# A change to a kernel

A Trainium2 kernel in raw Bass. Each change is traced through the code before it is run; then its result is given, and at the end why.

## The inputs

From the reference program:

~~~python
D_MODEL = 1024
BATCH = 1
SEQ = 512
DEPTH = 2
PLE_DIM = 256
ROPE_THETA = 500000.0
MAX_POS_OFFSET = 4096
A_HEAD_DIM = 64
A_HEADS = D_MODEL // (2 * A_HEAD_DIM)
A_ROT = A_HEAD_DIM // 4
A_PATTERNS = ((128, 1), (512, 4), (2048, 16))
B_HEADS = D_MODEL // 128
B_Q_LORA = 3 * D_MODEL // 8
B_KV_LORA = D_MODEL // 4
B_NOPE = 64
B_ROPE = 32
B_V = 64
C_HEAD_DIM = 64
C_HEADS = D_MODEL // (2 * C_HEAD_DIM)
C_ROT = C_HEAD_DIM // 4
D_FF = 256 * math.ceil(8 * D_MODEL / 3 / 256)
CONV_WIDTH = 3
Q_BLOCK = 128
LN_EPS = 1e-5
RMS_EPS = 1e-6
NEG_INF = -1e30
N_AB = (DEPTH + 1) // 2
N_C = DEPTH // 2
ALPHA = (2 * DEPTH) ** 0.25
BETA = (8 * DEPTH) ** -0.25
A_WIDTH = A_HEADS * A_HEAD_DIM
AB_IN = 3 * A_WIDTH + B_Q_LORA + B_KV_LORA + B_ROPE
AB_MIX = A_WIDTH + B_HEADS * B_V
C_QK = C_HEADS * 2 * C_HEAD_DIM
C_MIX = C_HEADS * 2 * C_HEAD_DIM
N_BRANCH = 4
BRANCH_WIDTH = D_MODEL // N_BRANCH
HEAD_DIM = 64
NSA_HEADS = BRANCH_WIDTH // HEAD_DIM
NSA_CMP_LEN = 32
def setup_inputs(seed=0):
    out = dict(first_inputs(seed))
    for name, value in second_inputs(seed + 1).items():
        if name != "x":
            out[name + "_2"] = value
    return out
def setup_inputs(seed=0):
    import zlib
    import numpy as np
    out = dict(_drawn_inputs(seed))
    spreads = {}
    factors = {'ab_q_norm': 8.0,
     'ab_kv_norm': 8.0,
     'c_subln': 8.0,
     'ffn_conv_b': 7.645,
     'cmp_pos_2': 5.358,
     'cmp_b1_2': 21.996,
     'cmp_b2_2': 8.0}
    for name, (base, spread) in spreads.items():
        noise = np.random.default_rng([zlib.crc32(name.encode()), seed]).standard_normal(out[name].shape)
        drawn = base * np.exp(spread * noise) if base else spread * noise
        out[name] = __import__('jax').numpy.asarray(drawn.astype(out[name].dtype))
    for name, factor in factors.items():
        out[name] = (out[name] * factor).astype(out[name].dtype)
    return out
~~~

## The kernel

This version passes the check below. Parts that the changes do not touch are left out, as marked.

~~~python
import math
from contextlib import ExitStack
import numpy as np
import concourse.bass as bass
from concourse import mybir
F32 = mybir.dt.float32
F32R = mybir.dt.float32r
BF16 = mybir.dt.bfloat16
I32 = mybir.dt.int32
ALU = mybir.AluOpType
ACT = mybir.ActivationFunctionType
AX_X = mybir.AxisListType.X
P = 128
S = 512
# ... lines 15 to 18 left out
HD = 64
# ... lines 20 to 86 left out
for _name, _width in [
    ("ident", P), ("ones", P), ("log_count", ST * S), ("cmp_bias", S), ("tri", P), ("cos2", S), ("sin2", S),
# ... lines 89 to 98 left out
def weight_stream(a):
# ... lines 100 to 105 left out
    for n, key in enumerate(BLOCKS):
        kind, at = key[0], key[1:]
# ... lines 108 to 126 left out
        elif kind == "vC":
            half, i = divmod(at[0], 4)
            put(n, _tile(w_qkv[256 * i:256 * i + 256, 2048 + S * half:2048 + S * half + S]))
# ... lines 130 to 135 left out
        elif kind == "down":
            layer, half, i = at
            put(n, _tile(a["ffn_w_down"][layer][256 * i:256 * i + 256, S * half:S * half + S]))
# ... lines 139 to 150 left out
        else:
            nq, kv, ng, pool, conv, fox, ff, gate, merge = np.split(a["w_in_2"][at[0]], split2[:-1], axis=1)
# ... lines 153 to 165 left out
            elif kind == "fq":
                w = fox[:, P * at[1]:P * at[1] + P]
            elif kind == "fk":
                w = fox[:, 256 + P * at[1]:256 + P * at[1] + P]
            elif kind == "fv":
                w = fox[S * at[1]:S * at[1] + S, 512:768]
# ... lines 172 to 195 left out
    for row in range(4):
# ... lines 197 to 212 left out
        for row, of_q, of_k in ((0, (1, 0, 0), (0, 0, 1)), (1, (0, 1, 0), (0, 0, 1)), (2, (0, 0, 1), (-1, 0, 0)),
                                (3, (0, 0, 1), (0, -1, 0))):
# ... lines 215 to 218 left out
def table_pack():
# ... lines 220 to 222 left out
    put("ident", np.eye(P, dtype=np.float32))
# ... lines 224 to 231 left out
    half = HD // 8
    inv = np.float32(ROPE_THETA) ** (-np.arange(half, dtype=np.float32) / np.float32(half))
    full = np.zeros(P, np.float32)
    for lo in (0, HD):
        full[lo:lo + 2 * half] = np.concatenate([-inv, inv])
# ... lines 237 to 258 left out
            made[64 * (g % 2):64 * (g % 2) + 64, l, 192 + 64 * (g // 2):256 + 64 * (g // 2)] = a["pool_w_2"][l, g]
    return made.reshape(P, -1)
def host_layout(a):
    cmp_pos = a["cmp_pos_2"].transpose(1, 3, 0, 2).reshape(P, DEPTH * CMP_LEN)
    b2v = np.broadcast_to(a["cmp_b2_2"][:, 1].reshape(1, -1), (P, DEPTH * HD))
    c = np.ascontiguousarray
    return {
        "weights": weight_stream(a),
        "x_t": c(_tile(c(a["x"][0].T))),
        "p_t": c(np.concatenate([_tile(c(a["p"][l, 0].T)) for l in range(DEPTH)], 1)),
        "positions": c(np.broadcast_to(a["positions"], (P, S))),
        "columns": column_pack(a),
        "tables": table_pack(),
        "small_w": small_weights(a),
        "cmp_pos": c(cmp_pos),
        "b2v": c(b2v),
        "lam": c(np.broadcast_to(a["c_lambda"].reshape(1, -1), (P, 4 * HD))),
    }
def attention_units():
    units = [("A", j) for j in range(A_HEADS // 2)] + [("B", j) for j in range(B_HEADS // 2)]
    units += [("C", h) for h in range(C_HEADS)]
    for layer in range(DEPTH):
        units += [(kind, layer, j) for j in range(2) for kind in ("slc", "win")]
        units += [("fox", layer, j) for j in range(2)]
    return units
def group_of(u):
    return ("nsa",) + u[1:] if u[0] in ("slc", "win") else u
UNITS = attention_units()
TURNS = [(u, i) for u in UNITS for i in range(ST)]
TURN_AT = {key: n for n, key in enumerate(TURNS)}
GROUPS = list(dict.fromkeys(group_of(u) for u in UNITS))
GROUP_AT = {u: GROUPS.index(group_of(u)) for u in UNITS}
def rope_jobs():
    jobs = [("kpe",)] + [("qkA", t) for t in range(8)] + [("qB", r) for r in range(2)]
    jobs += [("qkC", t) for t in C_ORDER]
    for layer in range(DEPTH):
        jobs += [(kind, layer) for kind in ("kskw", "nq0", "nq1", "kc")]
    return jobs
ROPES = rope_jobs()
# ... lines 298 to 303 stand in the diff
SWAP_B = [(i + 16) % 32 for i in range(32)]
TWO_PI = (6.28125, _c2, 2 * math.pi - 6.28125 - _c2)
X_PIECES = ((0, 1), (1, 2), (2, 4), (4, 6), (6, 8))
WARM = 4
EARLY = 4
CENTRED = (1, 3, 1, 3)
EARLY_RMS = (7, 7, 7)
AHEAD = 2
CONV_BANK = (0, 1, 2, 3, 0, 2)
PLE_BANK, GATE_BANK = (4, 6, 0, 1), (5, 7, 2, 3)
SQUARES_ODD = 6
C_AHEAD = 5
C_LATER = C_ORDER[C_AHEAD:]
C_SINGLE = 2 * len(C_LATER) + 2
SECOND_UPPER = ("ks", "kw", "fq0", "nq0", "fq1", "nq1", "fk0", "fk1")
FIRST_P_BANK = (0, 2, 1, 3)
ROUNDED = 7
GATE_ORDER = (2, 3, 4, 5, 0, 1, 6, 7)
def build(nc, dram, out):
    ctx = ExitStack()
    with ctx:
        def sb(name, shape, dt=F32):
            return ctx.enter_context(nc.sbuf_tensor(name, shape, dt))
        def sem(name):
            return ctx.enter_context(nc.semaphore(name))
        REGION = 134
        ring = sb("ring", [P, RING, BLK])
        w_both = sb("w_both", [P, 2, RING, BLK], F32R)
        w_parts = [w_both[:, 0], w_both[:, 1]]
        x = sb("x", [P, KD, S])
        region_at = nc.sbuf_base
        region = sb("region", [P, REGION * KB])
        cols = sb("cols", [P, NCOLS])
        tabs = sb("tabs", [P, TABS["log_count"]])
        rope_at = nc.sbuf_base
        rope_a = sb("rope_a", [P, 2, S])
        small_w = sb("small_w", [P, DEPTH * 320])
        cmp_pos = sb("cmp_pos", [P, DEPTH * CMP_LEN])
        b2v = sb("b2v", [P, DEPTH * HD])
        prob_at = nc.sbuf_base
        work = sb("work", [P, 6, S])
        prob, rope_tmp = work[:, 0:4, :], work[:, 4:6, :]
        std_at = nc.sbuf_base
        std = sb("std", [P, 2, S])
        rstd = sb("rstd", [P, 2, S])
        early_sum = rope_tmp[:, 0, :]
        unit = sb("unit", [P, 1])
        table_in = sb("table_in", [P, 2])
        negmax = sb("negmax", [P, 8])
        rowsum = sb("rowsum", [P, 8])
        rownorm = sb("rownorm", [P, 8])
        inverse_tmp = sb("inverse_tmp", [P, S // 32])
        drift_16, var_16, std_16 = (sb(name, [P, S // 32]) for name in ("drift_16", "var_16", "std_16"))
        cmp_negmax = sb("cmp_negmax", [P, 16])
# ... lines 358 to 363 stand in the diff
        def place(kb, *shape):
            at, n = int(kb * KB), int(np.prod(shape))
            assert at + n <= REGION * KB
            v = region[:, at:at + n]
            if len(shape) == 2:
                return v.rearrange("p (a b) -> p a b", a=shape[0])
            if len(shape) == 3:
                return v.rearrange("p (a b c) -> p a b c", a=shape[0], b=shape[1])
            if len(shape) == 4:
                return v.rearrange("p (a b c d) -> p a b c d", a=shape[0], b=shape[1], c=shape[2])
            return v
        def parts(name, kb, *shape, base=region_at):
            size = 4 * int(np.prod(shape))
            return [nc.alloc_sbuf_tensor_at(f"{name}_{part}", [P, *shape], F32R, offset=base + int(1024 * kb) + i * size)
                    for i, part in enumerate(("hi", "lo"))]
        def parts_at(name, kbs, *shape):
            return [nc.alloc_sbuf_tensor_at(f"{name}_{part}", [P, *shape], F32R, offset=region_at + 1024 * kb)
                    for kb, part in zip(kbs, ("hi", "lo"))]
        def col(name, i=0, rows=slice(0, P)):
            return cols[rows, COLS[name] + i:COLS[name] + i + 1]
        LATE_KB = REGION - (NTABS - TABS["cos2"]) / KB
        late = place(LATE_KB, NTABS - TABS["cos2"])
        def tab(name, width):
            if TABS[name] >= TABS["cos2"]:
                return late[:, TABS[name] - TABS["cos2"]:TABS[name] - TABS["cos2"] + width]
            return tabs[:, TABS[name]:TABS[name] + width]
        ident, ones = tab("ident", P), tab("ones", P)
        inv_count = tab("inv_count", 2 * S).rearrange("p (t s) -> p t s", t=2)
        moving = parts("moving", 0, KD, S)
        moving_c = parts("moving_c", 32, KD, S)
        z = place(32, KD, S)
        pt = [place(16, ST, S), place(24, ST, S)]
        pt_half = place(32, 2, 2, ST * 2 * P).rearrange("p h c (t q) -> p h c t q", t=ST)
        mix = place(48, KD, S)
        pos_raw, pos_f = mix[:, 0, :].bitcast(I32), mix[:, 1, :]
        lam_in = mix[:, 2, 0:4 * HD]
        masks_in = place(48 + 6, S + P)
        angle, rest = z[:, 0:2, :], z[:, 4:6, :]
        turns, half_sines, clipped = banks[:, 4:6, :], banks[:, 4:6, :], banks[:, 6:8, :]
# ... lines 403 to 442 left out
        decay_k, decay_q0 = parts("decay", 92, S)
# ... lines 444 to 505 left out
        constants_bf = sem("constants_bf")
# ... lines 507 to 559 left out
        for layer in range(DEPTH):
# ... lines 561 to 564 left out
            for key in ["kcvc", "small", "kskw", "vsvw", "blocks", "vc", "cmp_shift", "cmp_p", "decay", "cmp_pt", "pooled",
# ... lines 566 to 587 left out
        TOKENS = [slice(0, S // 2), slice(S // 2, S)]
# ... lines 589 to 600 left out
        def _(sp):
# ... lines 602 to 615 left out
            sp.dma_start(masks_in, dram["tables"][:, lo + ST * S:lo + ST * S + S + P]).then_inc(inputs_in, 16)
# ... lines 617 to 629 left out
        def _(pe):
# ... lines 631 to 719 left out
            def scores(u, i, q, k, extra, causal=False, in_parts=None):
# ... lines 721 to 734 left out
                for more in extra(u):
# ... lines 736 to 739 left out
            def heads_in_pairs(units, q, k, v, extra, causal=False, seed=None, between=None, last_rope=None,
# ... lines 741 to 743 left out
                def values(u, h, tiles):
                    g = GROUP_AT[u]
                    opens = not seed or u[0] == "fox"
# ... lines 747 to 766 left out
                for u, i in turns[:AHEAD]:
                    if second and i == 1:
                        second()
                    scores(u, i, q, k, extra, causal, in_parts)
# ... lines 771 to 776 left out
                def turn(u, i):
# ... lines 778 to 780 left out
                    for c in range(2):
                        pe.wait_ge(scaled, 2 * t + c + 1)
                        for kt in range(i + 1 if causal else ST):
                            mm = pe.transpose(psum[4 + c][:, kt * P:kt * P + P],
                                              prob_slot(u, t, c)[:, kt * P:kt * P + P], ident)
                    mm.then_inc(turned, 1)
                for first in range(0, len(turns), together):
                    group = range(first, first + together)
                    for n in group:
                        if n + AHEAD < len(turns):
                            scores(*turns[n + AHEAD], q, k, extra, causal, in_parts)
# ... lines 792 to 801 left out
            def sum_heads(g):
                if g:
                    pe.wait_ge(attended, GROUP_AT[("C", C_HEADS - 2)] + 1)
                for n in range(4 * g, 4 * g + 4):
                    rows = slice(32 * (n % 4), 32 * (n % 4) + 32)
# ... lines 807 to 809 left out
            def spread_heads(g):
# ... lines 811 to 813 left out
                for n in range(4 * g, 4 * g + 4):
                    rows = slice(32 * (n % 4), 32 * (n % 4) + 32)
                    if g:
                        pe.wait_ge(normed, T["normed"][("C", n - 4)])
                    pe.matmul(spread_bank(n), ident[rows, rows.start:rows.start + 1].broadcast_to([32, P]), rstd[rows, g, :],
                              start=True, stop=True).then_inc(c_spread, 1)
            def heads_blended(units, q, k, v, rhs, in_parts):
# ... lines 821 to 862 left out
                for n, (u, i) in enumerate(turns):
# ... lines 864 to 875 left out
                    for kt in range(ST):
                        mm = pe.transpose(c_turned_bank(n)[:, kt * P:kt * P + P], blend_slot(t, 0)[:, kt * P:kt * P + P], ident)
# ... lines 878 to 884 left out
                last_values(units[-1], 0, 2, slice(0, S - P))
                spread_heads(0)
                last_values(units[-1], 2, ST, slice(0, S - P))
                last_values(units[-1], 0, ST, slice(S - P, S))
# ... lines 889 to 929 left out
            def feed_forward(i):
# ... lines 931 to 936 left out
                def gate_and_up(it, par):
                    pe.wait_ge(hid_ready, 2 * it + (par + 1 + KF * layer))
                    for half in range(2):
                        b = n0 + 2 * par + half
                        half_of(4 * it + b, 0)
                        w = both(w_parts, np.s_[:, b % RING, :])
                        for k in range(KD):
# ... lines 944 to 946 left out
                            mm = passes(psum[2 * half + par][:], cols_of(w, k * P, P), moved(k), k == 0, k == KD - 1)
# ... lines 948 to 991 left out
            def project_p(layer, half):
                key = ("pleproj", layer, half)
# ... lines 994 to 1047 left out
            def mixer_b():
                pe.wait_ge(parts_ready, T["parts"][("lat", 4)])
                for i in range(3):
                    w = arrived(("qup", i))
                    for c in range(2):
                        n = 2 * i + c
                        if n >= 4:
                            pe.wait_ge(attended, GROUP_AT[("A", n - 2)] + 1)
                        for k in range(3):
                            if 3 * c + k == 4:
                                mm.then_inc(half_done, 1)
                                arrived(("qup", i), 1)
                            mm = passes(psum[n if n < 4 else n + 2][:], cols_of(w, (3 * c + k) * P, P), moved(k), k == 0, k == 2)
                    mm.then_inc(block_done, 1)
                w = arrived(("kvk", 0))
                for j in range(4):
                    if j == 2:
                        mm.then_inc(half_done, 1)
                        arrived(("kvk", 0), 1)
                    if j < 2:
                        pe.wait_ge(rope_freed, ROPE_AT[("qB", j)] + 1)
                    else:
                        pe.wait_ge(qb_stored, 2 * j - 2)
                    for k in range(2):
                        lo = j * 2 * P + k * P
                        mm = passes(psum[j][:], cols_of(w, lo, P), moved(3 + k), k == 0, k == 1)
                mm.then_inc(block_done, 1)
                pe.wait_ge(roped, ROPE_AT[("qB", 1)] + 1)
                pe.wait_ge(qb_stored, 8)
                values_b(0)
                values_b(1).then_inc(first_values, 1)
            def values_b(st):
                for k in range(2):
                    w = arrived(("kvv", 0), k)
                    mm = passes(psum[4 + st][:], cols_of(moved(3 + k), st * P, P), cols_of(w, k * S, S), k == 0, k == 1)
                    if (st, k) == (3, 0):
                        mm.then_inc(half_done, 1)
                return mm
            def heads_ab(kind):
# ... lines 1087 to 1093 stand in the diff
                half = lambda c: slice(HD * c, HD * c + HD)
                def q(u, c):
                    return qk_a[half(c), u[1], :] if u[0] == "A" else q_b[0:B_QK, 2 * u[1] + c, :]
                def k(u, c):
                    return qk_a[half(c), 4 + u[1], :] if u[0] == "A" else k_b[0:B_QK, 2 * u[1] + c, :]
                def v(u, t, c):
                    lo = HD * (2 * u[1] + c)
                    return v_ab[:, t, lo:lo + HD]
                def opened():
                    if kind == "A":
                        project_half(("qkA", 7), psum[7][:], moved, 0)
                    else:
                        values_b(3).then_inc(block_done, 1)
                        pe.wait_ge(v_stored, T["v"][("B", 1)])
                def before_second():
                    values_b(2)
                    pe.wait_ge(kb_stored, B_HEADS)
                def values_stored(n):
                    if n == 1:
                        pe.wait_ge(v_stored, T["v"][("B", 3)])
                def last_keys(n):
                    if n == 0:
                        project_half(("qkA", 7), psum[7][:], moved, 1)
                    elif n == 5:
                        pe.wait_ge(roped, ROPE_AT[("qkA", 7)] + 1)
                heads_in_pairs([u for u in UNITS if u[0] == kind], q, k, v, lambda u: [],
                               last_rope=("qkA", 6) if kind == "A" else None, opened=opened,
                               second=before_second if kind == "B" else None,
                               between=last_keys if kind == "A" else values_stored)
            def mixer_c():
                moved_c = lambda k: both(moving_c, np.s_[:, k, :])
                for half in range(2):
                    pe.wait_ge(x_ple, KD if half else KD - 2)
                    tokens_values([("vC", 4 * half + i) for i in range(4)], moved_c,
                                  [psum[4 * (1 - half) + i][:] for i in range(4)], S, 2, ready=("x", 1))
                for n, bank in enumerate((6, 7, 6)):
                    if n < 2:
                        pe.wait_ge(v_stored, T["v"][("C", n + 2)])
                    else:
                        pe.wait_ge(rope_freed, ROPE_AT[("qkC", C_ORDER[n - 2])] + 1)
                    project(("qkC", C_ORDER[n]), psum[bank][:], moved_c)
            def heads_c():
                half = lambda c: slice(HD * c, HD * c + HD)
                def parts_c(u, i):
                    return [[(c_upper[half(c), c_slot(t), :], c_lower[half(c), c_slot(t), :]) for t in (u[1], 8 + u[1])]
# ... lines 1139 to 1161 left out
            def turn_hidden(layer):
# ... lines 1163 to 1165 left out
                pe.matmul(turned, upper, ident[:, 0:2 * CMP_N], start=True, stop=False, skip_group_check=True)
                pe.matmul(turned, upper, ident[:, 2 * CMP_N:4 * CMP_N], start=False, stop=False, skip_group_check=True)
                pe.matmul(turned, lower, ident[:, 0:2 * CMP_N], start=False, stop=True,
                          skip_group_check=True).then_inc(hid_turned, 1)
            def tokens_first(layer):
                pe.wait_ge(stored, T["stored"][("gsig", layer)])
                for i in range(ST):
                    mm = pe.transpose(psum[6][:, i * P:i * P + P], gate_sig[:, i * P:i * P + P], ident)
                mm.then_inc(spread, 1)
                pe.wait_ge(prepared, T["prepared"][("vsvw", layer)])
                for i in range(ST):
                    mm = pe.transpose(psum[7][:, i * P:i * P + P], v_t[:, i * P:i * P + P], ident)
                mm.then_inc(spread, 1)
            def compressed_scores(layer):
# ... lines 1180 to 1182 left out
                for odd in range(2):
                    pe.matmul(psum[6 + odd][:, 0:2 * P], ident_bf[:], mask, start=True, stop=True)
                for i in range(ST):
                    for j in range(2):
                        lo = (2 * i + j) * CMP_N
                        for odd in range(2):
                            rows = slice(HD * odd, HD * odd + HD)
# ... lines 1190 to 1192 left out
            def compressed_transposes(layer):
                pe.wait_ge(prepared, T["prepared"][("cmp_p", layer)])
                for i in range(ST):
                    mm = pe.transpose(psum[7][:, i * P:i * P + P], cmp_p[:, i * P:i * P + P], ident)
                mm.then_inc(compress_step, 1)
            def project_second(layer):
# ... lines 1199 to 1238 left out
                project(("pool", layer, 1), psum[1][:], rhs)
                pe.wait_ge(prepared, T["prepared"][("vc", layer)])
                compressed_scores(layer)
                stored_at("pool1")
                pe.wait_ge(second_split, T["second"][("fk1", layer)])
                tokens_values([("fv", layer, i) for i in range(2)], rhs, [psum[i][:, 0:256] for i in range(4)], 256, 4)
                compressed_transposes(layer)
                def pool_products():
                    prepared_at("pooled")
                    for g in range(4):
                        rows = slice(HD * (g % 2), HD * (g % 2) + HD)
                        at = lo + 192 + HD * (g // 2)
                        pe.matmul(psum[4 + g][rows, :], small_w[rows, at:at + HD], mix[rows, 2 + g // 2, :], start=True,
                                  stop=True).then_inc(spread, 1)
                for t, before in enumerate(("fv0", "fv1", "fv2", "fv3", "cx0", "cb0")):
                    stored_at(before)
                    project(("conv", layer, t), psum[CONV_BANK[t]][:], rhs, halfway=pool_products if t == 5 else None)
            def heads_second(layer):
                half = lambda c: slice(HD * c, HD * c + HD)
                pe.wait_ge(stored, T["stored"][("cb1", layer)])
                pe.wait_ge(prepared, T["prepared"][("cu0", layer)])
                pe.wait_ge(cleared, N_CLEAR * (layer + 1))
                pe.wait_ge(prepared, T["prepared"][("cmp_pt", layer)])
                def seed(u):
                    pe.matmul(out_bank(u), vc_bd[:, u[2], :], cmp_pt, start=True, stop=True, skip_group_check=True)
                def gate_third(n):
                    if n == len(turns) - 1:
                        return
                    t, part = divmod(n + 1, 3)
                    if part == 0 and t:
                        pe.wait_ge(stored, T["stored"][(f"sr{t - 1}", layer)])
                    project_third(("sgate", layer, t), psum[7][:], part)
                def parts_second(u, i):
                    names = (f"fq{u[2]}", f"fk{u[2]}") if u[0] == "fox" else (f"nq{u[2]}", "kw" if u[0] == "win" else "ks")
                    return [[[part[half(c), :] for part in second_parts[name]] for name in names] for c in range(2)]
                def v(u, t, c):
                    if u[0] == "fox":
                        lo = HD * (2 * u[2] + c)
                        return v_f[:, t, lo:lo + HD]
# ... lines 1278 to 1287 stand in the diff
                    pe.wait_ge(prepared, T["prepared"][("cu1", layer)])
                heads_in_pairs([u for u in UNITS if len(u) == 3 and u[1] == layer], None, None, v, extra, in_parts=parts_second, causal=True, seed=seed,
                               between=gate_third, second=before_second, together=2)
            def merge(layer):
                n0 = AT[("merge", layer, 0, 0)]
                per = N_BRANCH + 1
                with pe.Fori(0, KD // 4) as it:
                    for d in range(4):
                        for i in range(N_BRANCH):
                            b = n0 + per * d + i
                            half_of(4 * per * it + b, 0)
                            pe.wait_ge(sig_ready, 16 * it + (4 * d + i + 1 + 32 * layer))
                            w = both(w_parts, np.s_[:, b % RING, :])
                            for k in range(KD):
                                if k == KD // 2:
                                    mm.then_inc(half_done, 1)
                                    half_of(4 * per * it + b, 1)
                                mm = passes(psum[i][:], cols_of(w, k * P, P), moved(k), k == 0, k == KD - 1)
                            mm.then_inc(block_done, 1)
                        b = n0 + per * d + N_BRANCH
                        half_of(4 * per * it + b, 0)
                        pe.wait_ge(merged, 4 * it + (d + 2 + KD * layer))
                        pe.wait_ge(parts_ready, T["parts"][("branch", layer, GATE_ORDER[-1])])
                        w = both(w_parts, np.s_[:, b % RING, :])
                        for i in range(N_BRANCH):
                            if i == 2:
                                mm.then_inc(half_done, 1)
                                half_of(4 * per * it + b, 1)
                            for k in range(2):
                                j = 2 * i + k
                                mm = passes(psum[4 + i][:], cols_of(w, j * P, P), both(branch, np.s_[:, j, :]), k == 0, k == 1)
                        mm.then_inc(block_done, 1)
                pe.wait_ge(sig_ready, N_BRANCH + 32 * (layer + 1))
                def out_part(n, tiles):
                    key = ("out2", layer, n)
                    w = arrived(key)
                    for k in tiles:
                        if k == KD // 2:
                            mm.then_inc(half_done, 1)
# ... lines 1327 to 1376 left out
        def _(act):
# ... lines 1378 to 1452 left out
                deviation(("C", 0), c_sums[0], P, col("eps_ln"), 0)
                for at in turns[-2:]:
                    copy_turned(*at)
                finish(units[-2])
                split_mix(1, range(2))
                finish(units[-1])
                split_mix(1, range(2, 4))
                deviation(("C", 1), c_sums[1], P, col("eps_ln"), 1)
                split_mix(1, range(4, C_HEADS))
            def load_p(layer):
                act.dma_start(p_in_t, dram["p_t"][:, layer * 2 * S:layer * 2 * S + 2 * S].rearrange(
                    "p (t s) -> p t s", t=2)).then_inc(p_loaded, 16)
            def setup():
                load_x(act, 0)
                load_x(act, 1)
                def first_block_upper(s, h):
                    at = slice(h * BLK // 2, (h + 1) * BLK // 2)
                    act.wait_ge(first_in if (s, h) == (0, 0) else full[s], 16)
                    act.activation(w_parts[0][:, s, at], ring[:, s, at], ACT.Copy).then_inc(first_upper, 1)
                for n in range(KD):
                    if n in (0, 2, 4, 6):
                        first_block_upper(n // 4, n // 2 % 2)
                    act.wait_ge(x_in[min(n, n // 2 + 1)], 16)
                    upper(("x", 0, n), moving[0][:, n, :], x[:, n, :])
                act.nop().then_inc(sig_ready, N_BRANCH)
                values(range(4), ("vA", 3), lambda i: v_ab[:, i, :], lambda i: psum[i])
                lo = TABS["log_count"]
                act.dma_start(log_count, dram["tables"][:, lo:lo + ST * S].rearrange("p (q k) -> p q k", q=ST)).then_inc(
                    later_in, 16)
                act.dma_start(small_w[:, :], dram["small_w"]).then_inc(later_in, 16)
                act.dma_start(cmp_pos[:, :], dram["cmp_pos"]).then_inc(later_in, 16)
                act.dma_start(b2v[:, :], dram["b2v"]).then_inc(later_in, 16)
                load_p(0)
                act.wait_ge(setup_dve, SETUP["rest"])
                act.activation(sin_a, clipped[:, 0, :], ACT.Sin)
                act.activation(sin_b, clipped[:, 1, :], ACT.Sin)
                act.activation(half_sines, clipped, ACT.Sin, scale=0.5).then_inc(sines_half, 1)
                act.wait_ge(sines_half, 1)
                act.activation(half_sines, half_sines, ACT.Square).then_inc(setup_act, 1)
# ... lines 1492 to 1498 stand in the diff
                    act.wait_ge(lat_raw, n + 1)
                    act.activation(lat_square[:, n, :], lat[:, n, :], ACT.Square).then_inc(squared, 1)
                deviation(("lat", 0), psum[6], Q_LORA, col("eps_rms"), 0)
                deviation(("lat", 1), psum[7], KV_LORA, col("eps_rms"), 1)
            def mixer_b():
                for h in range(B_HEADS):
                    act.wait_ge(block_done, done(("qup", 1 + h // 4)))
                    bank = psum[2 + h // 2 if h < 4 else 4 + h // 2]
                    act.activation(q_b[0:B_NOPE, h, :], bank[HD * (h % 2):HD * (h % 2) + HD, :], ACT.Copy,
                                   scale=B_QK ** -0.5).then_inc(qb_stored, 1)
                act.wait_ge(block_done, done(("kvk", 0)))
                for h in range(B_HEADS):
                    act.activation(k_b[0:B_NOPE, h, :], psum[h // 2][HD * (h % 2):HD * (h % 2) + HD, :],
                                   ACT.Copy).then_inc(kb_stored, 1)
            def split_mix(layer, tiles):
                for n in tiles:
                    act.wait_ge(normed, T["normed"][("C", n)])
                    upper(("mix", layer, n), moving[0][:, n, :], mix_c[:, n, :] if n < 4 else spread_bank(n))
            def scaled_ahead(i):
                tiles = z_ffn if i % 2 else z
                act.wait_ge(block_done, done(("down", i // 2, 0, 0) if i % 2 else ("mixout", i // 2, 0)))
                if i % 2:
                    act.wait_ge(x_joined, i // 2 + 1)
                for n in range(direct(i), KD):
                    act.activation(tiles[:, n, :], x[:, n, :], ACT.Copy, scale=ALPHA).then_inc(prescaled, 1)
            def keep_first_p(layer, n):
                if n < 3:
                    act.wait_ge(p_projected, 3 * layer + n + 1)
                else:
                    act.wait_ge(block_done, done(("pleproj", layer, 0)))
                act.activation(first_p[n], psum[FIRST_P_BANK[n]][:], ACT.Copy).then_inc(p_kept, 1)
            def norm_squares(i):
                src = z_ffn if i % 2 else z
                if i % 2 == 0:
                    act.wait_ge(p_loaded, 16 * (i // 2 + 1))
                    act.wait_ge(parts_ready, T["parts"][("mix", i // 2, KD - 1)])
                    upper(("p", i // 2), p_parts[0][:, :, :], p_in_t)
                scaled_ahead(i)
                through_bank = range(1, 4 if i % 2 else KD - 1)
# ... lines 1538 to 1615 left out
            def mixer_c():
                for half in range(2):
                    act.wait_ge(block_done, done(("vC", 4 * half + 3)))
                    for st in range(ST):
                        act.activation(v_c[:, st, S * half:S * half + S], psum[4 * (1 - half) + st][:],
# ... lines 1621 to 1656 left out
            def zero_blocks(c):
                rows = slice(HD * c, HD * c + HD)
# ... lines 1659 to 1663 left out
            def project_second(layer):
# ... lines 1665 to 1674 left out
                for c in range(2):
                    rows = slice(HD * c, HD * c + HD)
# ... lines 1677 to 1726 left out
                for g in range(4):
                    act.wait_ge(spread, 6 * layer + g + 3)
                    rows = slice(HD * (g % 2), HD * (g % 2) + HD)
                    store(mix[rows, 2 + g // 2, :], psum[4 + g][rows, :],
                          scale=col("pool_scale", 2 * layer + g // 2, rows))
            def upper_weights(layer, i):
                n = AT[("w1", layer, 0)] + i
                act.wait_ge(full[n % RING], 16 * (n // RING) + 16)
                for h, spent in enumerate((half_done, block_done)):
                    at = slice(h * BLK // 2, (h + 1) * BLK // 2)
# ... lines 1737 to 1773 left out
        def _(dve):
# ... lines 1775 to 1792 left out
            def rope_second(job, tile, sin, scale=1.0, outs=None, late_bank=None):
# ... lines 1794 to 1796 left out
                for out, at in outs or [(tile, slice(0, rows))]:
# ... lines 1798 to 1807 left out
            def normalize(key, tiles, gains, buf, behind=None, first=None, bank=None):
                dve.wait_ge(std_ready, T["std"][key])
                inverse(rstd[:, buf, :], std[:, buf, :], slice(0, P))
# ... lines 1811 to 1861 left out
                normalised(*turns[-1])
                finish(units[-1])
                for _, step in pending:
                    step()
            def setup():
                dve.nop().then_inc(hid_ready, 2)
                dve.nop().then_inc(merged, 2)
                for n in range(KD):
                    lower(("x", 0, n), both(moving, np.s_[:, n, :]), x[:, n, :])
                dve.wait_ge(inputs_in, 16 * N_INPUTS)
                n = [0]
                def step(ins):
                    n[0] += 1
                    ins.then_inc(setup_dve, 1)
                    dve.wait_ge(setup_dve, n[0])
                step(dve.tensor_copy(pos_f, pos_raw))
                for j, name in ((0, "inv_a"), (1, "inv_b")):
                    dve.tensor_scalar(angle[:, j, :], pos_f, col(name), None, ALU.mult)
                step(dve.memset(std[:, 0, 0:1], 0.0))
                step(dve.tensor_scalar(turns, angle[:, :, :], 1.0 / (2 * math.pi), 12582912.0, ALU.mult, ALU.add))
                step(dve.tensor_scalar(turns, turns, -12582912.0, None, ALU.add))
                step(dve.scalar_tensor_tensor(out=rest[:, :, :], in0=turns, scalar=-TWO_PI[0],
                                              in1=angle[:, :, :], op0=ALU.mult, op1=ALU.add))
                for part in TWO_PI[1:]:
                    step(dve.scalar_tensor_tensor(out=rest[:, :, :], in0=turns, scalar=-part,
                                                  in1=rest[:, :, :], op0=ALU.mult, op1=ALU.add))
                step(dve.tensor_scalar(clipped, rest[:, :, :], 3.1415925, -3.1415925, ALU.min, ALU.max))
                assert n[0] == SETUP["rest"], n
                dve.tensor_tensor(lam_in[:, 0:HD], lam_in[:, 0:HD], lam_in[:, HD:2 * HD], ALU.mult)
                step(dve.tensor_tensor(lam_in[:, 2 * HD:3 * HD], lam_in[:, 2 * HD:3 * HD], lam_in[:, 3 * HD:4 * HD], ALU.mult))
                step(dve.tensor_reduce(neg_lam[:, 0:2], lam_in.rearrange("p (a b) -> p a b", a=2)[:, :, 0:HD], AX_X, ALU.add))
                assert n[0] == SETUP["lam_sums"], n
                dve.wait_ge(setup_act, 1)
                dve.tensor_scalar(cos_a, half_sines[:, 0, :], -2.0, 1.0, ALU.mult, ALU.add)
                step(dve.tensor_scalar(cos_b, half_sines[:, 1, :], -2.0, 1.0, ALU.mult, ALU.add))
                dve.wait_ge(setup_act, 2)
                step(dve.tensor_tensor(neg_lam[:, 4:5], neg_lam[:, 3:4], neg_lam[:, 2:3], ALU.subtract))
                link(dve.tensor_scalar(neg_lam[:, 5:6], neg_lam[:, 4:5], -LAMBDA_INIT, None, ALU.add))
                dve.memset(neg_lam[:, 4:5], 1.0)
# ... lines 1901 to 1908 stand in the diff
                rope_second(("kpe",), kpe[0:B_QK, :], sin_b[0:B_QK, :])
                steps = latent_norms()
                for t in range(7):
                    scale = HD ** -0.5 if t < 4 else 1.0
                    dve.wait_ge(block_done, done(("qkA", t)))
                    rope_first(("qkA", t), psum[t % 4][:], qk_a[:, t, :], cos_a, SWAP_A, scale)
                    if t < 6:
                        rope_second(("qkA", t), qk_a[:, t, :], sin_a, scale)
                        steps[t]()
            def mixer_b():
                dve.wait_ge(block_done, done(("qup", 0)))
                for r in range(2):
                    rope_first(("qB", r), psum[r][:], q_rope[:, r, :], cos_b, SWAP_B, B_QK ** -0.5)
                for r in range(2):
                    outs = [(q_b[B_NOPE:B_QK, 4 * r + c, :], slice(B_ROPE * c, B_ROPE * c + B_ROPE)) for c in range(4)]
                    rope_second(("qB", r), q_rope[:, r, :], sin_b, B_QK ** -0.5, outs)
            def latent_norms():
                steps = []
                for j, (name, lo, hi) in enumerate((("q_norm", 0, 3), ("kv_norm", 3, 5))):
                    def invert(j=j):
                        dve.wait_ge(std_ready, T["std"][("lat", j)])
                        inverse(rstd[:, j, :], std[:, j, :], slice(0, P))
                    steps.append(invert)
                    for n in range(lo, hi):
                        def scale(n=n, j=j, gain=col(name, n - lo)):
                            dve.scalar_tensor_tensor(out=lat[:, n, :], in0=lat[:, n, :], scalar=gain,
                                                     in1=rstd[:, j, :], op0=ALU.mult, op1=ALU.mult).then_inc(normed, 1)
                        steps.append(scale)
                return steps
            def split_here(key, n, src):
                dve.tensor_copy(moving[0][:, n, :], src).then_inc(hi_ready, 1)
                lower(key, both(moving, np.s_[:, n, :]), src)
            def mixed_steps():
                def split(n):
                    dve.wait_ge(block_done, done(("qup", 2) if n < 3 else ("kvv", 0)))
                    dve.wait_ge(attended, GROUP_AT[("A" if n < 4 else "B", n % 4)] + 1)
                    split_here(("mix", 0, n), n, mix[:, n, :])
                return [(2 if n < 4 else ST * (n - 3) + 4, lambda n=n: split(n)) for n in range(KD)]
            def latent_steps():
# ... lines 1948 to 2116 left out
            def per_layer(layer):
                for n in range(KD):
                    dve.wait_ge(ple_sig, KD * layer + n + 1)
                    dve.wait_ge(block_done, done(("pleproj", layer, 1)))
                    if n < 4:
                        dve.wait_ge(p_kept, 4 * layer + n + 1)
                        bank, other = psum[GATE_BANK[n]][:], first_p[n]
                    else:
                        bank, other = psum[PLE_BANK[n % 4]][:], sig_p[:, n, :]
                    dve.tensor_tensor(bank, other, bank, ALU.mult).then_inc(ple_term, 1)
# ... lines 2127 to 2301 left out
            def project_second(layer):
# ... lines 2303 to 2322 left out
                for c in range(2):
                    rows = slice(HD * c, HD * c + HD)
# ... lines 2325 to 2337 left out
                def lower_keys(key, c):
# ... lines 2339 to 2341 left out
                    for rows in (slice(0, HD), slice(HD, P)):
# ... lines 2343 to 2369 left out
                for h in range(4):
                    rows = slice(32 * h, 32 * h + 32)
# ... lines 2372 to 2415 left out
                def mean(src, g):
                    rows = slice(HD * (g % 2), HD * (g % 2) + HD)
# ... lines 2418 to 2450 left out
            def heads_second(layer):
# ... lines 2452 to 2455 left out
                attention([u for u in UNITS if len(u) == 3 and u[1] == layer],
                          lambda u: mix[:, (6 if u[0] == "fox" else 0) + u[2], :], causal=True, gate=gate,
                          first=[(3, step) for step in convolution_steps(layer)])
            def merge(layer):
                for t in GATE_ORDER:
                    if t in (0, 1, 6, 7):
                        dve.wait_ge(attended, GROUP_AT[("win" if t < 2 else "fox", layer, t % 2)] + 1)
# ... lines 2463 to 2508 left out
        def _(pool):
            pool.memset(unit[:, :], 1.0).then_inc(unit_set, 1)
            pool.wait_ge(unit_set, 1)
            def split(s, n, used=None, between=None):
                pool.wait_ge(full[s], 16 * (n // RING) + 16 if isinstance(n, int) else used[0])
                for h, spent in enumerate((half_done, block_done)):
                    at = slice(h * BLK // 2, (h + 1) * BLK // 2)
# ... lines 2516 to 2533 left out
            def split_half(n, h):
                s, at = n % RING, slice(h * BLK // 2, (h + 1) * BLK // 2)
# ... lines 2536 to 2556 left out
            def split_first_p(layer):
                n = AT[("pleproj", layer, 0)]
                pool.wait_ge(full[n % RING], 16 * (n // RING) + 16)
                for h in range(2):
                    at = slice(h * BLK // 2, (h + 1) * BLK // 2)
# ... lines 2562 to 2576 left out
            def split_rounded(n):
                layer, s = BLOCKS[n][1], n % RING
                for h in range(2):
                    at = slice(h * BLK // 2, (h + 1) * BLK // 2)
# ... lines 2581 to 2593 left out
            for s in range(RING):
                for h in range(2):
                    at = slice(h * BLK // 2, (h + 1) * BLK // 2)
# ... lines 2597 to 2638 left out
~~~

## The check

Each version is built for the chip and then run in the instruction-level simulator with its race detector on. The run must end, and the outputs must be finite and agree with the reference within bounds. A version can fail by a data race, a semaphore race, a deadlock, NaN or inf, wrong values, a read of memory that it has not written, or a refusal by the build. The simulator fills memory that was never written with NaN and refuses most reads of bytes that still belong to an earlier tile.

## Change 1, to the kernel above

~~~diff
--- before.py
+++ after.py
@@ -298,6 +298,7 @@
 ROPE_AT = {key: n for n, key in enumerate(ROPES)}
 N_INPUTS, N_LATER = 5, 4
 N_CLEAR = 7
+N_CONSTANTS = 7
 SETUP = {"rest": 8, "lam_sums": 10, "all": 13}
 _c2 = round((2 * math.pi - 6.28125) * 2 ** 21) / 2 ** 21
 SWAP_A = [(i + 8) % 16 if i < 16 else i for i in range(32)]
@@ -358,6 +359,7 @@
         neg_lam = sb("neg_lam", [P, 8])
         ident_bf = sb("ident_bf", [P, P], BF16)
         tri_bf = sb("tri_bf", [P, P], BF16)
+        ident_turned, tri_turned = sb("ident_turned", [P, P], BF16), sb("tri_turned", [P, P], BF16)
         cmp_bias_bf = sb("cmp_bias_bf", [P, S], BF16)
         banks = ctx.enter_context(nc.psum_tensor("bank", [P, 8, S], F32))
         psum = [banks[:, i, :] for i in range(8)]
@@ -1087,7 +1089,7 @@
                 if kind == "A":
                     pe.wait_ge(v_stored, T["v"][("A", 3)])
                     pe.wait_ge(roped, ROPE_AT[("qkA", 5)] + 1)
-                    pe.wait_ge(constants_bf, 3)
+                    pe.wait_ge(constants_bf, N_CONSTANTS)
                 else:
                     pe.wait_ge(kb_stored, 4)
                     pe.wait_ge(kpe_spread, B_HEADS // 2)
@@ -1278,10 +1280,15 @@
                     return (v_s if u[0] == "slc" else v_w)[:, t, :]
                 def decay(bank, u, c, i):
                     return bank, (decay_q0, decay_q1)[u[2]][half(c), i * P:i * P + P], decay_k[half(c), 0:i * P + P]
-                def diagonal(bank, u, c, i):
-                    return bank[:, i * P:i * P + P], ident_bf[:], tri_bf[:]
+                def diagonal_of(h):
+                    def diagonal(bank, u, c, i):
+                        rows, of = half(c), (h + c) % 2
+                        return (bank[:, i * P:i * P + P], (ident_bf, ident_turned)[of][rows, :],
+                                (tri_bf, tri_turned)[of][rows, :])
+                    return diagonal
+                diagonal = [diagonal_of(0), diagonal_of(1)]
                 turns = [(u, i) for u in UNITS if len(u) == 3 and u[1] == layer for i in range(ST)]
-                extra = lambda u: [decay, diagonal] if u[0] == "fox" else [diagonal]
+                extra = lambda u: [decay, *diagonal] if u[0] == "fox" else diagonal
                 def before_second():
                     pe.wait_ge(stored, T["stored"][("pm3", layer)])
                     gate_third(-1)
@@ -1492,7 +1499,7 @@
                 act.wait_ge(setup_dve, SETUP["lam_sums"])
                 act.activation(neg_lam[:, 2:4], neg_lam[:, 0:2], ACT.Exp).then_inc(setup_act, 1)
             def mixer_a():
-                act.wait_ge(constants_bf, 3)
+                act.wait_ge(constants_bf, N_CONSTANTS)
                 for n in range(5):
                     act.wait_ge(block_done, done(("lat", n)))
                     act.activation(lat[:, n, :], psum[n % 4][:], ACT.Copy).then_inc(lat_raw, 1)
@@ -1901,8 +1908,12 @@
                 dve.tensor_scalar(neg_lam[:, 6:7], col("subln"), 1.0 - LAMBDA_INIT, None, ALU.mult)
                 dve.tensor_copy(ident_bf[:], ident).then_inc(constants_bf, 1)
                 dve.tensor_copy(tri_bf[:], masks_in[:, S:S + P]).then_inc(constants_bf, 1)
+                for c in range(2):
+                    rows, others = slice(HD * c, HD * c + HD), slice(HD - HD * c, P - HD * c)
+                    dve.tensor_copy(ident_turned[rows, :], ident[others, :]).then_inc(constants_bf, 1)
+                    dve.tensor_copy(tri_turned[rows, :], masks_in[others, S:S + P]).then_inc(constants_bf, 1)
                 dve.tensor_copy(cmp_bias_bf[:], masks_in[:, 0:S]).then_inc(constants_bf, 1)
-                dve.wait_ge(constants_bf, 3)
+                dve.wait_ge(constants_bf, N_CONSTANTS)
             def mixer_a():
                 dve.wait_ge(block_done, done(("kpe", 0)))
                 rope_first(("kpe",), psum[1][0:B_QK, :], kpe[0:B_QK, :], cos_b[0:B_QK, :], SWAP_B)
~~~

### Trace

**Step 1. The hunks.**
- H1: adds `N_CONSTANTS = 7`.
- H2: adds two SBUF tensors `ident_turned`, `tri_turned`, each [128, 128] bf16.
- H3: the TensorE wait in `heads_ab("A")` on `constants_bf` goes from 3 to 7.
- H4: the one `diagonal` matmul (128 rows of `ident_bf` against `tri_bf`) becomes two matmuls of 64 rows each. Both use `rows = half(c)`, write `bank[:, i*P:i*P+P]`, and pick operands by `of = (h + c) % 2`. `extra` returns both.
- H5: the ScalarE wait in `mixer_a` goes from 3 to 7.
- H6: four VectorE copies fill the turned tensors, each adding 1 to `constants_bf`; the VectorE wait goes to 7.

**Step 2. The count on `constants_bf` (H1, H3, H5, H6).** Increments in program order: `ident_bf` 1, `tri_bf` 2, the loop with c = 0 gives 3 and 4, c = 1 gives 5 and 6, `cmp_bias_bf` 7. The total equals `N_CONSTANTS`.

The three printed waits (`pe`, `act`, `dve`) all ask for 7, the final value, which only all seven increments can meet. Could a wait for 3 remain and now be met too early? The printed code names the semaphore only at its creation, at these waits and at the increments. No wait asks for more than 7, so no hang arises from the count.

**Step 3. Indices and legality of the new copies (H6).**
- c = 0: `rows` = 0:64, `others` = slice(64, 128).
- c = 1: `rows` = 64:128, `others` = slice(0, 64).

Every partition of both turned tensors is written once. Input and output each span 64 partitions and 128 columns, fp32 to bf16, SBUF to SBUF. The start partitions are 0 and 64, both quadrant boundaries.

Is a copy whose output starts 64 partitions from its input legal on VectorE? The Trainium skill, "VectorE: DVE Perf Modes", ties the build refusal NCC_IBIR297 and the hang to instructions with two SBUF inputs that start apart. Its model of held instructions treats the output's start quadrant separately from the inputs'. A `tensor_copy` has one input, so neither condition is met.

**Step 4. Sources and neighbours of the copies.** `ident` is `tabs[...]` and `masks_in` is loaded by `sp.dma_start(masks_in, ...).then_inc(inputs_in, 16)`. VectorE has passed `dve.wait_ge(inputs_in, 16 * N_INPUTS)` before these lines, and the new copies read subsets of the bytes that the two copies before them read. The load of `tabs` is left out.

No new copy reads what a neighbour writes. The four destinations are disjoint halves.

Can `masks_in` be overwritten under the new reads? It lies at KB 54 of `region`, inside `mix` (`place(48, KD, S)`). Later VectorE writers come after `dve.wait_ge(constants_bf, N_CONSTANTS)`. ScalarE's `lat` writes come after its wait for 7, and TensorE's attention after its own. Each engine that waited for the last old reader now waits for all seven copies.

**Step 5. First reads of the turned tensors.** The readers are the TensorE matmuls in `heads_second`. TensorE has executed `pe.wait_ge(constants_bf, N_CONSTANTS)` in `heads_ab("A")`. `UNITS` lists the A units before the slc, win and fox units, and the kernel already depends on this wait for `tri_bf`. The calling sequence is left out. The tensors are never rewritten, so no later hazard exists on them.

**Step 6. The arithmetic (H4).** A matmul gives lhsT.T @ rhs. The old term was I.T @ tri = tri. The new terms:
- c = 0, h = 0: of = 0, `ident_bf[0:64]` against `tri_bf[0:64]`. Output row m gets tri[m] for m < 64, and zero otherwise.
- c = 0, h = 1: of = 1, `ident_turned[0:64]` = ident[64:128], `tri_turned[0:64]` = tri[64:128]. Output rows 64..127 get tri[m].
- c = 1, h = 0: of = 1, `ident_turned[64:128]` = ident[0:64] with tri[0:64], filling rows 0..63.
- c = 1, h = 1: of = 0, `ident_bf[64:128]` with `tri_bf[64:128]`, filling rows 64..127.

The two terms sum to tri for either c. Each product is a mask value times 1 or 0; a large finite mask times 0 is 0, and the old full identity formed the same products. The columns run `i*P` = 0:128 at i = 0, 256:384 at i = 2 and 384:512 at i = 3, all inside one bank.

The sum holds only if the second matmul accumulates. A second `start=True` would overwrite the scores. The `start` and `stop` flags are set in the loop `for more in extra(u):`, whose body is left out. The printed fox list `[decay, diagonal]` shows that this loop already handles a list of two terms into a bank that holds scores, and the diff changes only the list's length, to 2 and 3.

**Step 7. Operand legality and PSUM banks on TensorE.** lhsT is [64, 128] bf16 and rhs is [64, 128] bf16, both starting at partition 64c. The Trainium skill, "TensorE: Matmul & The Clock Gate", requires the row tile position to match that start at 0, 32, 64 or 96, which holds. The output covers all 128 partitions from 0.

Do two row tiles now write one bank together? The Trainium skill, "PSUM — Partial Sum Buffer", states that different row tiles must not write one bank at once and that this raises a collision or gives wrong sums.

The writers into head c's scores all use the same rows. `parts_second` slices `part[half(c), :]`, `decay` slices `[half(c), ...]` on both operands, and both new matmuls use `half(c)`. This is the purpose of the turned tensors: rows 64..127 of the mask are reachable from partitions 0..63 and the reverse. All writes for one c therefore share a row tile.

For c = 0 against c = 1, the score matmuls are already on different row tiles. A score row spans up to `i*P + P` = 512 fp32 columns at i = 3, a whole 2 KiB bank, so the two heads cannot share a bank there. The choice of `bank` is left out.

A later 128-row write reuses the bank only after the softmax readers, under waits that the diff does not move.

**Step 8. Semaphores tied to the extras.** If the completion increment sits on the last matmul of the group, it moves to the second diagonal, and the increment count per call stays. Those lines are left out. The printed code shows no semaphore counted per extra term: A and B units pass `lambda u: []`, and slc and fox lists already differ in length. Matmuls complete in program order on TensorE, so an increment on the last one covers the earlier ones.

**Step 9. Space (H2).** Growth is 2 × 128 × 2 = 512 bytes per partition. The total cannot be formed, since `RING`, `BLK`, `KB`, `NCOLS` and `TABS` are left out. The bases `region_at`, `rope_at`, `prob_at` and `std_at` are taken before the new allocations, so every aliased tensor keeps its address. `cmp_bias_bf` shifts by 512 bytes and stays aligned.

**Step 10. Weighing.** No fault follows from the printed lines. The counts agree at 7, the turned tensors are fully written before use, and the two half products rebuild the mask. The open risks are an SBUF overflow from 512 more bytes and the unseen flags in `scores`. The riskiest new access is the pair of 64-row matmuls into the score bank, closed by `rows, of = half(c), (h + c) % 2`, which keeps them on the row tile of that head's scores, with their reads ordered by `pe.wait_ge(constants_bf, N_CONSTANTS)`. The forecast is that this version passes.

Verdict before the run: it passes the check (chance of passing: 82 in 100).

### Result

The version passed the check. It also gave the right result on a Trainium2 chip.

## Why change 1 passed

A near version failed with a data race:

~~~text
PsumBankConflict: PSUM bank conflict (core 0): PE WRITE(bank) and the earlier PE WRITE(bank) both use PSUM bank 0, partitions 0-31, and nothing orders them: the earlier instruction is PE instruction #6605 and engine PE is only synchronized with PE instructions through #6570. PSUM collision: two Tensor Engine matmuls from different row tiles (stationary operands at SBUF partitions 0 and 64, tiling mode 64x128) write the same PSUM bank quadrant (partitions 0-127 and 0-127) without ordering. The PE array runs different row tiles of one tiling mode concurrently; on trn2 this is NRT error 1004 (PSUM_COLLISION) at 4 or more fp32 columns per matmul and silently wrong sums at 1-2 columns.
[cut]
~~~

From that version to this one (the hunks that bear on the fault; 3 others are left out):

~~~diff
--- before.py
+++ after.py
@@ -359,4 +360,5 @@
         ident_bf = sb("ident_bf", [P, P], BF16)
         tri_bf = sb("tri_bf", [P, P], BF16)
+        ident_turned, tri_turned = sb("ident_turned", [P, P], BF16), sb("tri_turned", [P, P], BF16)
         cmp_bias_bf = sb("cmp_bias_bf", [P, S], BF16)
         banks = ctx.enter_context(nc.psum_tensor("bank", [P, 8, S], F32))
@@ -1279,8 +1281,9 @@
                 def decay(bank, u, c, i):
                     return bank, (decay_q0, decay_q1)[u[2]][half(c), i * P:i * P + P], decay_k[half(c), 0:i * P + P]
-                def diagonal_of(other):
+                def diagonal_of(h):
                     def diagonal(bank, u, c, i):
-                        rows = half(c ^ other)
-                        return bank[:, i * P:i * P + P], ident_bf[rows, :], tri_bf[rows, :]
+                        rows, of = half(c), (h + c) % 2
+                        return (bank[:, i * P:i * P + P], (ident_bf, ident_turned)[of][rows, :],
+                                (tri_bf, tri_turned)[of][rows, :])
                     return diagonal
                 diagonal = [diagonal_of(0), diagonal_of(1)]
@@ -1906,6 +1909,10 @@
                 dve.tensor_copy(ident_bf[:], ident).then_inc(constants_bf, 1)
                 dve.tensor_copy(tri_bf[:], masks_in[:, S:S + P]).then_inc(constants_bf, 1)
+                for c in range(2):
+                    rows, others = slice(HD * c, HD * c + HD), slice(HD - HD * c, P - HD * c)
+                    dve.tensor_copy(ident_turned[rows, :], ident[others, :]).then_inc(constants_bf, 1)
+                    dve.tensor_copy(tri_turned[rows, :], masks_in[others, S:S + P]).then_inc(constants_bf, 1)
                 dve.tensor_copy(cmp_bias_bf[:], masks_in[:, 0:S]).then_inc(constants_bf, 1)
-                dve.wait_ge(constants_bf, 3)
+                dve.wait_ge(constants_bf, N_CONSTANTS)
             def mixer_a():
                 dve.wait_ge(block_done, done(("kpe", 0)))
~~~

The change splits the 128-row mask matmul into two 64-row matmuls into the same `bank[:, i * P:i * P + P]`. The place where this could break is the row tile of those two writes. The deciding rule is the one that step 7 cites, and the near version's message agrees with it: TensorE matmuls from different row tiles of one tiling mode must not write one bank quadrant without ordering.

The near version took `rows = half(c ^ other)`. For either c, one matmul had its operands at partition 0 and the other at partition 64, and both wrote partitions 0-127 of one bank. The message reports this: "stationary operands at SBUF partitions 0 and 64, tiling mode 64x128". It gives the earlier write as PE instruction #6605 and the last synchronized instruction as #6570; the printed part names no source line. The pair is likely the `other = 1` diagonal against a write from `half(c)`.

This version keeps `rows, of = half(c), (h + c) % 2`. Both matmuls sit on the row tile that `parts_second` and `decay` use for head c. The other half of the mask comes from `ident_turned` and `tri_turned`, whose halves are swapped by `slice(HD - HD * c, P - HD * c)`. The four new copies raise `constants_bf` from 3 to 7, which `pe.wait_ge(constants_bf, N_CONSTANTS)` awaits. The near version on a chip: not run.

The trace in hindsight. Step 7 decided it: all writes for one c share the row tile `half(c)`, the property that the near version lacked. Steps 4 and 5 rested on left-out lines (the load of `tabs`, the calling sequence). Step 6 inferred accumulation from the unprinted body of `for more in extra(u):`, step 7 inferred separate banks for the two heads and took the waits before a bank's reuse from unprinted lines, step 8 guessed where the increment sits, and step 9 could not form the SBUF total. The build and the agreement with the reference settle the 512 added bytes and the flags. The chip run shows the partition-shifted `tensor_copy` gave right values in that run.

To carry over. When a 128-row matmul is split into 64-row matmuls that write one PSUM bank, check the SBUF start partition of each one's operands: unordered writers of one tiling mode into a bank quadrant must share a row tile; here the other half of the operand was copied onto the same partitions and the copies counted in the semaphore its reader waits on.
